# A change to a kernel

A Trainium2 kernel in Tile. Each change is traced through the code before it is run; then its result is given, and at the end why.

## The inputs

From the reference program:

~~~python
D_MODEL = 1024
BATCH = 1
SEQ = 512
DEPTH = 1
DEC_BATCH = 8
DEC_SEQ = 8
PAST_LEN = 4096
PAGE_SIZE = 128
CONV_W = 4
N_BRANCH = 3
EPS = 1e-6
RG_WIDTH = D_MODEL // 2
RG_BLOCKS = 8
RG_BLOCK = RG_WIDTH // RG_BLOCKS
RG_C = 8.0
S5_WIDTH = D_MODEL // 2
S5_GROUP = 16
S5_GROUPS = S5_WIDTH // S5_GROUP
S5_STATE = 64
GDN_HEADS = 4
GDN_DK = 128
GDN_DV = 128
GDN_QK = GDN_HEADS * GDN_DK
GDN_V = GDN_HEADS * GDN_DV
QKV_WIDTH = 2 * GDN_QK + GDN_V
GDN_CHUNK = 64
D_FF = ((8 * D_MODEL + 3 * 256 - 1) // (3 * 256)) * 256
N_IN = 2 * RG_WIDTH + S5_WIDTH + QKV_WIDTH + GDN_V + 2 * GDN_HEADS + N_BRANCH * D_MODEL
kernel_name = "hybrid_rglru_s5_gdn_decode_step"
_first_inputs = setup_inputs
_narrow_inputs = setup_inputs
~~~

## The kernel

This version passes the check below. Parts that the changes do not touch are left out, as marked.

~~~python
import math
from contextlib import ExitStack
import concourse.bass as bass
import concourse.tile as tile
from concourse import mybir
from concourse._compat import with_exitstack
F32 = mybir.dt.float32
F32R = mybir.dt.float32r
I32 = mybir.dt.int32
AF = mybir.ActivationFunctionType
OP = mybir.AluOpType
PSUM = bass.MemoryType.PSUM
DRAM = bass.MemoryType.DRAM
D = 1024
NT = 576
NP = 512
NB = 8
NTS = 8
NH = 288
# ... lines 20 to 22 left out
EPS = 1e-6
PADW = 3 + NP + NB * (3 + NTS)
CW = PADW - 3
SOFF = 3 + NP
# ... lines 27 to 32 stand in the diff
               ("rg_cw", 16), ("rg_cb", 4), ("rg_ba", 4), ("rg_bx", 4), ("rg_lam", 4), ("rg_h0", 32),
               ("glu_b", 4), ("gdn_cw", 48), ("nw", 1), ("a_log", 4), ("dt_b", 4),
               ("s5_d", 32), ("s5_are", 48), ("s5_aim", 48), ("s5_ldt", 48),
# ... lines 36 to 41 left out
for _k, _w in (("ident", 128), ("tri", 128), ("ones", 128), ("lvl", 7 * 128), ("tris", 64), ("bones", 64),
               ("bsel", 8), ("sgn", 2)):
    CON[_k] = (_n, _w)
    _n += _w
NCON = _n
IDX = {"rgx": 0, "rgg": 4, "u": 8, "q": 12, "k": 16, "v": 20, "z": 24, "gate": 28}
@with_exitstack
# ... lines 49 to 61 stand in the diff
        cnt[0] += 1
        return f"{s}_{cnt[0]}"
    def dump(name, ap):
        if dbg and name in dbg:
            SY.dma_start(dbg[name], ap)
# ... lines 67 to 69 left out
    def P(k):
        a, w = PAR[k]
        return par[:, a:a + w]
    def C(k):
        a, w = CON[k]
        return con[:, a:a + w]
    ident, tri, ones = C("ident"), C("tri"), C("ones")
    lvl = C("lvl").rearrange("p (l n) -> p l n", l=7)
    def small(sp, w, tag, dt=F32):
        return sp.tile([128, w], dt, name=nm(tag), tag=f"c_{tag}_{w}")
    def rsqrt_cols(sp, dst, src, n, pr, scale, eps, post=1.0):
# ... lines 81 to 85 left out
        V.tensor_scalar(v, src, scale, eps, op0=OP.mult, op1=OP.add)
        V.tensor_scalar(t, v.bitcast(I32), 1, None, op0=OP.logical_shift_right)
# ... lines 88 to 97 left out
        V.tensor_scalar(r, x, coefs[0], None, op0=OP.mult)
        for c in coefs[1:]:
            V.scalar_tensor_tensor(r, r, c, x, op0=OP.add, op1=OP.mult)
    def exp_cols(sp, dst, src, n, em1=None, alloc=None):
# ... lines 102 to 105 left out
        V.tensor_scalar(k, k, 12582912.0, None, op0=OP.subtract)
# ... lines 107 to 109 left out
        V.tensor_scalar(e.bitcast(I32), k, 127.0, 8388608.0, op0=OP.add, op1=OP.mult)
# ... lines 111 to 113 left out
        V.scalar_tensor_tensor(dst, r, 1.0, e, op0=OP.add, op1=OP.mult)
# ... lines 115 to 120 left out
        V.tensor_scalar(a, e, 2.0, None, op0=OP.add)
        V.reciprocal(a, a)
        V.tensor_tensor(z, e, a, op=OP.mult)
        V.tensor_tensor(a, z, z, op=OP.mult)
        horner(e, a, [1.0 / (2 * j + 1) for j in range(8, 0, -1)])
        V.scalar_tensor_tensor(z, e, 1.0, z, op0=OP.add, op1=OP.mult)
        V.tensor_scalar(a, src, 0.0, None, op0=OP.max)
        V.scalar_tensor_tensor(dst, z, 2.0, a, op0=OP.mult, op1=OP.add)
    KC = 4
    def wload(src, n):
        raw = wp.tile([128, n, 128], F32, name=nm("wr"), tag="wr", bufs=2)
        SY.dma_start(raw, src)
        out = []
        for a in range(0, n, KC):
# ... lines 135 to 142 stand in the diff
        n, k0 = len(x), 0
        for hi, lo, c in ws:
            for half in range(2):
                acc = ps[:, half, 0:NH]
                sl = slice(half * NH, half * NH + NH)
                for k in range(c):
                    xh, xl = x[k0 + k]
                    PE.matmul(acc, hi[:, k, :], xh[:, sl], start=k0 + k == 0, stop=False)
                    PE.matmul(acc, hi[:, k, :], xl[:, sl], start=False, stop=False)
                    PE.matmul(acc, lo[:, k, :], xh[:, sl], start=False, stop=k0 + k == n - 1)
            k0 += c
    def mmps(name="mm"):
        return psm.tile([128, 2, 512], F32, name=nm(name), tag="mm")
    def gemm(src, x, n=KT):
        w = wload(src, n)
        ps = mmps()
        mm3(ps, w, x)
        return ps
    def pv(ps):
        return ps[:, :, 0:NH]
    def tv(t):
        return t[:, 0:NT].rearrange("p (a n) -> p a n", a=2)
    def split(x, pool, tag, scale=None):
        if pool is None:
            hi, lo = T("brh", F32R)[:, :NT], T("brl", F32R)[:, :NT]
        else:
            hi = pool.tile([128, NT], F32R, name=nm(tag + "h"), tag=tag + "h")
            lo = pool.tile([128, NT], F32R, name=nm(tag + "l"), tag=tag + "l")
        if scale is None:
            S.activation(hi, x, AF.Copy)
            V.tensor_tensor(lo, x, hi.bitcast(F32), op=OP.subtract)
        else:
# ... lines 175 to 194 stand in the diff
            n *= d_
        v = t[:, 0:n]
        if len(dims) == 1:
            return v
        ax = "abcd"[:len(dims)]
        return v.rearrange("p (" + " ".join(ax) + ") -> p " + " ".join(ax),
                           **{a_: d_ for a_, d_ in zip(ax, dims)})
# ... lines 202 to 208 stand in the diff
    for k in range(KT):
        t = T("x")
        SY.dma_start(t[:, :NT], i["x"][:, k, :])
        xs.append(t)
        if k == 0:
            SY.dma_start(par, i["par"])
    ss = T("ss")
    for k in range(KT):
        if k == 0:
            S.activation(ss[:, :NT], xs[0][:, :NT], AF.Square)
        else:
            sq = T("sq")
            S.activation(sq[:, :NT], xs[k][:, :NT], AF.Square)
            V.tensor_tensor(ss[:, :NT], ss[:, :NT], sq[:, :NT], op=OP.add)
    rps = rows_of_rsqrt(cp, ss, 1.0 / D, EPS)
    h = []
    for k in range(KT):
        V.scalar_tensor_tensor(tv(xs[k]), tv(xs[k]), P("g_pre")[:, k:k + 1], pv(rps), op0=OP.mult, op1=OP.mult)
        h.append(split(xs[k][:, :NT], hp, "h"))
    def w_in(idx):
# ... lines 229 to 242 stand in the diff
    for n in range(5):
        w = 128 if n < 4 else 64
        PE.transpose(cps[:w, 8 * n:8 * n + 8], abr[0:8, 128 * n:128 * n + w], ident[0:8, 0:8])
    abc = cp.tile([128, 5, 8], F32, name="abcs")
# ... lines 247 to 251 left out
    V.tensor_scalar(beta, beta, 0.5, 0.5, op0=OP.mult, op1=OP.add)
# ... lines 253 to 264 left out
    for hd in range(4):
# ... lines 266 to 271 left out
    egl = cp.tile([128, 4, 4], F32, name="egl")
    S.activation(egl, cps[:, 32:48].rearrange("p (n c) -> p n c", c=4), AF.Exp)
    egls = cp.tile([128, 4, 8], F32, name="egls")
# ... lines 275 to 299 left out
        return y
    def two_part(t):
        return t[:, 0:NP], t[:, SOFF:SOFF + 11 * NB].rearrange("p (b t) -> p b t", t=11)[:, :, 0:NTS]
# ... lines 303 to 308 stand in the diff
        ps = w_in(IDX["u"] + m)
        u = T("u")
        uv = u[:, 0:NT].rearrange("p (j c) -> p j c", j=8)
# ... lines 312 to 318 stand in the diff
    NM = 4 * NS
    NE = NM + 80
    lt = {}
    for k in ("t1", "t2", "t3", "cr", "ci"):
        lt[k] = sp.tile([128, NS], F32, name="s5_" + k)
    are, aim = P("s5_are"), P("s5_aim")
    dts = sp.tile([128, NS], F32, name="s5_dt")
    exp_cols(sp, dts, P("s5_ldt"), NS)
    def S5T(name, *dims):
        return cut(sp5.tile([128, SW], F32, name=nm(name), tag="S"), dims)
# ... lines 329 to 334 left out
    exp_cols(sp, ee, ar, NM, em1=em, alloc=S5T)
    th = S5T("s5th", NE)
# ... lines 337 to 344 left out
    cs = S5T("s5cs", NE)
    V.tensor_scalar(nn, th, 2.0 / math.pi, 12582912.0, op0=OP.mult, op1=OP.add)
    V.tensor_scalar(nn, nn, 12582912.0, None, op0=OP.subtract)
# ... lines 348 to 352 left out
    V.tensor_tensor(x2, th, th, op=OP.mult)
    horner(sn, x2, [(-1.0) ** j / math.factorial(2 * j + 1) for j in range(5, 0, -1)])
    V.scalar_tensor_tensor(sn, sn, 1.0, th, op0=OP.add, op1=OP.mult)
    horner(cs, x2, [(-1.0) ** j / math.factorial(2 * j) for j in range(6, 0, -1)])
    V.tensor_scalar(th, nn, 0.25, 12582912.0, op0=OP.mult, op1=OP.add)
    V.tensor_scalar(th, th, 12582912.0, None, op0=OP.subtract)
    V.scalar_tensor_tensor(nn, th, -4.0, nn, op0=OP.mult, op1=OP.add)
    V.scalar_tensor_tensor(x2, nn, -1.0, nn, op0=OP.mult, op1=OP.min)
    V.scalar_tensor_tensor(nn, x2, 2.0, nn, op0=OP.add, op1=OP.mult)
    V.tensor_scalar(x2, x2, 1.0, None, op0=OP.add)
    t_ = S5T("s5t", NE)
    cm = S5T("s5cm", NE)
    V.tensor_tensor(t_, sn, nn, op=OP.mult)
    V.tensor_tensor(cm, cs, x2, op=OP.mult)
    V.tensor_tensor(cm, cm, t_, op=OP.subtract)
    V.scalar_tensor_tensor(cm, x2, -1.0, cm, op0=OP.add, op1=OP.add)
    V.tensor_tensor(t_, sn, x2, op=OP.mult)
    V.scalar_tensor_tensor(sn, cs, 1.0, nn, op0=OP.add, op1=OP.mult)
    V.tensor_tensor(sn, sn, t_, op=OP.add)
    V.tensor_scalar(cs, cm, 1.0, None, op0=OP.add)
# ... lines 373 to 376 left out
    V.tensor_tensor(dn, are, are, op=OP.mult)
    V.tensor_tensor(tq, aim, aim, op=OP.mult)
    V.tensor_tensor(dn, dn, tq, op=OP.add)
    V.reciprocal(dn, dn)
    V.tensor_tensor(lt["cr"], n1, are, op=OP.mult)
    V.tensor_tensor(tq, n2, aim, op=OP.mult)
    V.tensor_tensor(lt["cr"], lt["cr"], tq, op=OP.add)
    V.tensor_tensor(lt["cr"], lt["cr"], dn, op=OP.mult)
    V.tensor_tensor(n2, n2, are, op=OP.mult)
    V.tensor_tensor(n1, n1, aim, op=OP.mult)
    V.tensor_tensor(n2, n2, n1, op=OP.subtract)
# ... lines 388 to 391 left out
    for a in range(4):
        sl = slice(NS * a, NS * a + NS)
# ... lines 394 to 411 left out
    for a in range(6):
# ... lines 413 to 421 left out
        V.tensor_tensor(et[1][:, :, b:2 * b], e1, e2, op=OP.subtract)
    r8 = sp.tile([128, 16], F32, name="s5_r8")
    V.tensor_copy(r8, ee[:, NM - 16:NM])
    sgn = C("sgn")
# ... lines 426 to 445 stand in the diff
        V.tensor_tensor(bb[:, 0], bb[:, 0], t1, op=OP.add)
        V.tensor_tensor(t1, bc4[:, 0], col("ci"), op=OP.mult)
        V.tensor_tensor(bb[:, 1], bc4[:, 1], col("cr"), op=OP.mult)
        V.tensor_tensor(bb[:, 1], bb[:, 1], t1, op=OP.subtract)
        V.tensor_scalar(bc4[:, 2], bc4[:, 2], sgn[:, 1:2], None, op0=OP.mult)
        V.tensor_scalar(bc4[:, 3], bc4[:, 3], -1.0, None, op0=OP.mult)
        for a in range(2):
# ... lines 453 to 470 left out
            g_ = S5T("gm", 4, 128)
            gm.append(g_)
            tps = pss.tile([128, 4, 128], F32, name=nm("gtp"), tag="sm")
            for b_ in range(4):
                PE.transpose(tps[:, b_, :], bl[:, b_].rearrange("p d h -> p (d h)"), ident)
            S.activation(g_, tps, AF.Copy)
            kps = pss.tile([128, 4, 128], F32, name=nm("ktp"), tag="sm")
            for b_ in range(4):
                PE.matmul(kps[:, b_, :], brep[:, b_].rearrange("p d h -> p (d h)"),
# ... lines 480 to 486 stand in the diff
            xpv = xp[:, 0:288].rearrange("p (g c) -> p g c", c=72)
            for b_ in range(4):
                g = 2 * b_ + a
                PE.matmul(xpv[:, b_, :], gm[g // 4][:, g % 4, :], x[:, g, :], start=True, stop=True)
# ... lines 491 to 496 left out
        t1 = S5T("zt1", 4, 64)
        t2 = S5T("zt2", 4, 64)
        V.tensor_tensor(t1, er, Xr, op=OP.mult)
        V.tensor_tensor(t2, ei, Xi, op=OP.mult)
        V.tensor_tensor(z[:, 0], t1, t2, op=OP.subtract)
        t1 = S5T("zt1", 4, 64)
        t2 = S5T("zt2", 4, 64)
        V.tensor_tensor(t1, er, Xi, op=OP.mult)
        V.tensor_tensor(t2, ei, Xr, op=OP.mult)
        V.tensor_tensor(z[:, 1], t1, t2, op=OP.add)
        zs = S5T("zs", 2, 4, 64)
# ... lines 508 to 513 left out
        st = S5T("st", 8, 72)
        stv = st.rearrange("p (q e) c -> p e q c", e=2)
        G.memset(st[:, :, 0:1], 0.0)
        for ri in range(2):
            t1 = S5T("zt1", 4, 64)
# ... lines 519 to 522 left out
            for e in range(2):
                pr = slice(64 * e, 64 * e + 64)
# ... lines 525 to 528 left out
        for ri in range(2):
            t1 = sp.tile([128, 4, 8], F32, name=nm("ft1"), tag="ft1")
# ... lines 531 to 537 left out
        for a in range(2):
            yp = pss.tile([128, 512], F32, name=nm("s5yp"), tag="sm")
            ypv = yp[:, 0:288].rearrange("p (g c) -> p g c", c=72)
            for b_ in range(4):
                g = 4 * a + b_
                PE.matmul(ypv[:, b_, :], tm[:, g, :], x[:, g, :], start=True, stop=False)
                PE.matmul(ypv[:, b_, :], cl[g // 4][:, g % 4, 1:9, :].rearrange("p d h -> p (d h)"), st[:, g, :],
                          start=False, stop=True)
            V.tensor_tensor(y[:, 4 * a:4 * a + 4, :], y[:, 4 * a:4 * a + 4, :], ypv, op=OP.add)
        sq = S5T("s5sq", 8, 72)
# ... lines 548 to 554 stand in the diff
    softplus_cols(cp, spc, nl_, 4)
    rc = cp.tile([128, 4, 4], F32, name="rgc")
    V.tensor_scalar(rc[:, 0, :], spc, 2.0, None, op0=OP.mult)
    V.tensor_scalar(rc[:, 1, :], spc, -4.0, None, op0=OP.mult)
    V.tensor_scalar(rc[:, 2, :], P("rg_ba"), 0.5, None, op0=OP.mult)
    V.tensor_scalar(rc[:, 3, :], P("rg_bx"), 0.5, None, op0=OP.mult)
    hout = cp.tile([128, 4, 9], F32, name="hout")
    def gelu2(t, x, sq):
        S.activation(sq, x, AF.Square)
        V.tensor_scalar(sq, sq, 0.044715, 1.0, op0=OP.mult, op1=OP.add)
        V.tensor_tensor(sq, sq, x, op=OP.mult)
        S.activation(sq, sq, AF.Tanh, scale=math.sqrt(2.0 / math.pi))
        V.scalar_tensor_tensor(t, sq, 1.0, x, op0=OP.add, op1=OP.mult)
    def rg(m):
        ps = w_in(IDX["rgx"] + m)
# ... lines 570 to 593 stand in the diff
        V.tensor_scalar(a_, a_, -1.0, 1.0, op0=OP.mult, op1=OP.add)
        S.activation(th, th, AF.Sqrt)
        V.scalar_tensor_tensor(ti, ti, 1.0, xc[:, :NT], op0=OP.add, op1=OP.mult)
        V.scalar_tensor_tensor(th, a_, 1.0, th, op0=OP.add, op1=OP.mult)
        V.scalar_tensor_tensor(ti, ti, 0.5, th, op0=OP.mult, op1=OP.mult)
# ... lines 599 to 602 left out
        V.tensor_tensor(bv, bv, t8, op=OP.add)
        V.memset(av, 0.0)
        hh = T("rh")
        V.tensor_tensor_scan(hh[:, :NT], a_, ti, 0.0, op0=OP.mult, op1=OP.add)
        G.tensor_copy(hout[:, m, 0:1], hh[:, NP - 1:NP])
        G.tensor_copy(hout[:, m, 1:9], hh[:, NP:NT].rearrange("p (b t) -> p b t", t=NTS)[:, :, NTS - 1])
# ... lines 609 to 618 stand in the diff
            ps = w_in(IDX["gate"] + 8 * b + m)
            t = T("gt")
            S.activation(tv(t), pv(ps), AF.Tanh, scale=0.5)
            ps = mmps()
            mm3(ps, wload(i[name][m // 2][:, 4 * (m % 2):4 * (m % 2) + 4, :], 4), y)
            if not acc or len(acc) <= m:
                a = ap_.tile([128, NT], F32, name=nm("acc"), tag="acc")
                acc.append(a)
                dst = a
            else:
                dst = T("mt")
            if perm:
                for half in range(2):
                    f = lambda t_: t_[:, 0:NT].rearrange("p (c j) -> p j c", j=8)[:, 4 * half:4 * half + 4, :]
                    V.scalar_tensor_tensor(f(dst), f(t), 1.0, ps[:, half, 0:NH].rearrange("p (j c) -> p j c", j=4),
                                           op0=OP.add, op1=OP.mult)
            else:
# ... lines 636 to 659 stand in the diff
            pad = pad_in(ps, P("gdn_hist")[:, 24 * s:24 * s + 24], 4 + s)
            w = P("gdn_cw")[:, 4 * s:4 * s + 4]
            y = conv(pad, [w[:, a:a + 1] for a in range(4)], 0.0)
            t = T("sl")
            S.activation(t[:, :CW], y[:, :CW], AF.Tanh, scale=0.5)
            dst = kqe[:, 0, :] if nme == "k" else T(nme + "2")[:, :NT]
            tp_, ts_ = two_part(t)
            yp_, ys_ = two_part(y)
            V.scalar_tensor_tensor(dst[:, 0:NP], tp_, 1.0, yp_, op0=OP.add, op1=OP.mult)
            V.scalar_tensor_tensor(dst[:, NP:NT].rearrange("p (b t) -> p b t", t=NTS), ts_, 1.0, ys_,
                                   op0=OP.add, op1=OP.mult)
            out.append(dst)
# ... lines 672 to 699 stand in the diff
            return r
        kq = BB("kq", 2, NT)
        r = rows(cc[:, 0, :], ident)
# ... lines 703 to 719 stand in the diff
                            op0=OP.subtract, op1=OP.min)
        V.tensor_scalar(dts, rs[:64, 128:192], gc[:64, 4, hd:hd + 1], 0.0, op0=OP.subtract, op1=OP.min)
        S.activation(dt, dt, AF.Exp)
        S.activation(dts, dts, AF.Exp)
# ... lines 724 to 730 stand in the diff
                n = 2 * a + b
                sl = slice(128 * n, 128 * n + 128)
                PE.matmul(kp[:, b], k2[:, sl], kq[:, :, sl], start=True, stop=True)
            for b in range(2):
# ... lines 735 to 748 stand in the diff
                PE.transpose(tps[:, n, :], src[:, 128 * n:128 * n + 128], ident)
            V.tensor_tensor(dst[:, 0:4, :], tps, cl[:, 0:4, None].to_broadcast([128, 4, 128]), op=OP.mult)
        tps = pss.tile([128, 4, 128], F32, name=nm("tpss"), tag="sm")
# ... lines 752 to 774 stand in the diff
                    m = min(2, cnt_ - a)
                    pp = pss.tile([128, 2, 2, 128], F32, name=nm("pp"), tag="sm")
                    for b in range(m):
                        n = a + b
# ... lines 779 to 883 stand in the diff
    def post(psf, scale, eps, gname, alloc, emit):
        ss_, mx = None, []
        for m in range(8):
            ps = psf(m)
# ... lines 888 to 890 left out
            sq = T("sq")
# ... lines 892 to 896 left out
        rps = rows_of_rsqrt(tp, ss_, scale, eps)
# ... lines 898 to 912 left out
    ss = T("ss")
    for k in range(KT):
        if k == 0:
            S.activation(ss[:, :NT], x1[0], AF.Square)
        else:
            sq = T("sq")
            S.activation(sq[:, :NT], x1[k], AF.Square)
            V.tensor_tensor(ss[:, :NT], ss[:, :NT], sq[:, :NT], op=OP.add)
    rps = rows_of_rsqrt(tp, ss, 1.0 / D, EPS)
# ... lines 922 to 935 left out
        S.activation(tv(t), pv(pg), AF.Tanh, scale=0.5)
        V.scalar_tensor_tensor(tv(t), tv(t), 1.0, pv(pg), op0=OP.add, op1=OP.mult)
        V.tensor_tensor(tv(t), tv(t), pv(pu), op=OP.mult)
        act.append(split(t[:, :NT], fp, "f"))
    def down(m):
# ... lines 941 to 943 left out
        ps = mmps()
# ... lines 945 to 953 left out
def pack(inp):
# ... lines 955 to 957 left out
    cc = np.ascontiguousarray
# ... lines 959 to 975 left out
    wd = kt(g["ffn_w_down"][0])
    out["w_down"] = cc(wd)
    rw = np.zeros((4, 2, 128, 128), f)
# ... lines 979 to 1001 left out
    def lam(v):
        dup = np.tile(v.T, (2, 1))
        pr = v.reshape(16, 128).T
# ... lines 1005 to 1011 left out
    br, bi = (g[k][0].transpose(1, 0, 2) for k in ("s5_b_re", "s5_b_im"))
# ... lines 1013 to 1015 left out
    s0 = np.stack([g[k][0].reshape(8, 16, 128).transpose(2, 1, 0) for k in ("state_s5_re", "state_s5_im")], 1)
# ... lines 1017 to 1032 left out
    same = r[:, None] // 8 == r[None, :] // 8
# ... lines 1034 to 1042 left out
def unpack(r):
    import numpy as np
    cc = np.ascontiguousarray
# ... lines 1046 to 1050 left out
    s5 = r["s5"].transpose(1, 3, 2, 0).reshape(2, 9, 32, 64)
    gs = r["gdn_s"].transpose(2, 0, 1, 3)
    res = [y[:NP].reshape(1, NP, D), y[NP:].reshape(NB, NTS, D)]
    for sl in (slice(0, 1), slice(1, 9)):
        res += [a[sl][None] for a in (rgc, rgh, s5[0], s5[1], gdc, gs)]
    return tuple(cc(a) for a in res)
# ... lines 1057 to 1072 left out
~~~

## The check

Each version is built for the chip and then run in the instruction-level simulator with its race detector on. The run must end, and the outputs must be finite and agree with the reference within bounds. A version can fail by a data race, a semaphore race, a deadlock, NaN or inf, wrong values, a read of memory that it has not written, or a refusal by the build. The simulator fills memory that was never written with NaN and refuses most reads of bytes that still belong to an earlier tile. Tile gives a tile its slot at its first write; tiles of one tag take their slots in the order in which the code first writes them, while other ready work may be reordered; a deadlock over slots is found when the kernel is built.

## Change 1, to the kernel above

~~~diff
--- before.py
+++ after.py
@@ -27,6 +27,7 @@
 TW = 608
 BW = 1152
 SW = 576
+HIPRI = 20000
 PAR = {}
 _n = 0
 for _k, _w in (("g_pre", 8), ("g_post", 8), ("g_preff", 8), ("g_postff", 8),
@@ -49,13 +50,14 @@
 def hybrid_step(ctx: ExitStack, tc: tile.TileContext, i, o, dbg=None):
     nc = tc.nc
     V, S, G, PE, SY = nc.vector, nc.scalar, nc.gpsimd, nc.tensor, nc.sync
+    DQ = nc.sync
     const = ctx.enter_context(tc.tile_pool(name="const", bufs=1))
     wp = ctx.enter_context(tc.tile_pool(name="wp", bufs=4))
     hp = ctx.enter_context(tc.tile_pool(name="hp", bufs=8))
     ap_ = ctx.enter_context(tc.tile_pool(name="accp", bufs=8))
     tp = ctx.enter_context(tc.tile_pool(name="tp", bufs=1))
     psm = ctx.enter_context(tc.tile_pool(name="psm", bufs=2, space=PSUM))
-    pss = ctx.enter_context(tc.tile_pool(name="pss", bufs=4, space=PSUM))
+    pss = ctx.enter_context(tc.tile_pool(name="pss", bufs=3, space=PSUM))
     dr = ctx.enter_context(tc.tile_pool(name="dr", bufs=1, space=DRAM))
     cnt = [0]
     def nm(s):
@@ -135,8 +137,9 @@
             c = min(KC, n - a)
             hi = wp.tile([128, c, 128], F32R, name=nm("wh"), tag="wh")
             lo = wp.tile([128, c, 128], F32R, name=nm("wl"), tag="wl")
-            S.activation(hi, raw[:, a:a + c, :], AF.Copy)
-            V.tensor_tensor(lo, raw[:, a:a + c, :], hi.bitcast(F32), op=OP.subtract)
+            with tc.high_priority(offset=HIPRI):
+                S.activation(hi, raw[:, a:a + c, :], AF.Copy)
+                V.tensor_tensor(lo, raw[:, a:a + c, :], hi.bitcast(F32), op=OP.subtract)
             out.append((hi, lo, c))
         return out
     def mm3(ps, ws, x):
@@ -175,20 +178,28 @@
             S.activation(hi, x, AF.Copy, scale=scale)
             V.scalar_tensor_tensor(lo, x, scale, hi.bitcast(F32), op0=OP.mult, op1=OP.subtract)
         return hi, lo
-    def rows_of_rsqrt(sp, ss, scale, eps):
+    def rows_of_rsqrt(sp, ss, scale, eps, small_=False):
         cps = pss.tile([128, 512], F32, name=nm("cps"), tag="sm")
         for b in range(6):
             PE.matmul(cps[:96, b:b + 1], ss[:, 96 * b:96 * b + 96], ones[:, 0:1], start=True, stop=True)
         rc = small(sp, 6, "rs_o")
         rsqrt_cols(sp, rc[:96], cps[:96, 0:6], 6, 96, scale, eps)
-        rps = psm.tile([128, 2, 512], F32, name=nm("rows"), tag="mm")
+        if small_:
+            rps = [sr("rows"), sm("rows")]
+        else:
+            full = mmps("rows")
+            rps = [full[:, 0], full[:, 1]]
         for b in range(6):
             a, c = divmod(b, 3)
-            PE.matmul(rps[:, a, 96 * c:96 * c + 96], rc[:96, b:b + 1].to_broadcast([96, 128]), ident[:96, :96],
+            PE.matmul(rps[a][:, 96 * c:96 * c + 96], rc[:96, b:b + 1].to_broadcast([96, 128]), ident[:96, :96],
                       start=True, stop=True)
-        return rps
+        return rps if small_ else full
     def T(name, dt=F32):
         return tp_cur[0].tile([128, TW], dt, name=nm(name), tag="T")
+    def sr(name):
+        return pss.tile([128, 512], F32, name=nm(name), tag="sr", bufs=1)
+    def sm(name):
+        return pss.tile([128, 512], F32, name=nm(name), tag="sm")
     def cut(t, dims):
         n = 1
         for d_ in dims:
@@ -202,7 +213,7 @@
     def TT(name, *dims):
         return cut(T(name), dims)
     mix = ExitStack()
-    tp1 = mix.enter_context(tc.tile_pool(name="tp1", bufs=19))
+    tp1 = mix.enter_context(tc.tile_pool(name="tp1", bufs=17))
     cp = mix.enter_context(tc.tile_pool(name="cp", bufs=1))
     tp_cur = [tp1]
     xs = []
@@ -229,14 +240,17 @@
         return gemm(i["w_in"][idx], h)
     wab = cp.tile([128, 8, 8], F32, name="wab")
     SY.dma_start(wab, i["w_ab"])
-    abh = wp.tile([128, 8, 128], F32R, name="abh", tag="abh", bufs=1)
-    abl = wp.tile([128, 8, 128], F32R, name="abl", tag="abl", bufs=1)
-    G.memset(abh.bitcast(F32), 0.0)
-    G.memset(abl.bitcast(F32), 0.0)
-    V.tensor_copy(abh[:, :, 0:8], wab)
-    V.tensor_tensor(abl[:, :, 0:8], wab, abh[:, :, 0:8].bitcast(F32), op=OP.subtract)
-    ps = psm.tile([128, 2, 512], F32, name="abps", tag="mm")
-    mm3(ps, [(abh[:, 0:4], abl[:, 0:4], 4), (abh[:, 4:8], abl[:, 4:8], 4)], h)
+    wab_s = []
+    for a in range(0, 8, KC):
+        hi = wp.tile([128, KC, 128], F32R, name=nm("abh"), tag="wh")
+        lo = wp.tile([128, KC, 128], F32R, name=nm("abl"), tag="wl")
+        G.memset(hi.bitcast(F32), 0.0)
+        G.memset(lo.bitcast(F32), 0.0)
+        V.tensor_copy(hi[:, :, 0:8], wab[:, a:a + KC, :])
+        V.tensor_tensor(lo[:, :, 0:8], wab[:, a:a + KC, :], hi[:, :, 0:8].bitcast(F32), op=OP.subtract)
+        wab_s.append((hi, lo, KC))
+    ps = mmps("abps")
+    mm3(ps, wab_s, h)
     abr = T("abr")
     S.activation(tv(abr)[0:8], pv(ps)[0:8], AF.Copy)
     cps = pss.tile([128, 512], F32, name="abc", tag="sm")
@@ -303,6 +317,9 @@
     ph1 = ExitStack()
     sp = ph1.enter_context(tc.tile_pool(name="sp", bufs=1))
     sp5 = ph1.enter_context(tc.tile_pool(name="sp5", bufs=14))
+    rp = ph1.enter_context(tc.tile_pool(name="rp", bufs=3))
+    def R(name):
+        return rp.tile([128, NT], F32, name=nm(name), tag="R")
     us = dr.tile([512, 8, 72], F32, name="us")
     ys = dr.tile([512, 8, 72], F32, name="ys")
     def s5_u(m):
@@ -312,7 +329,7 @@
         for half in range(2):
             S.activation(uv[:, :, 36 * half:36 * half + 36], ps[:, half, 0:NH].rearrange("p (c j) -> p j c", j=8),
                          AF.Copy)
-        SY.dma_start(us[128 * m:128 * m + 128].rearrange("p j c -> p (j c)"), u[:, :NT])
+        DQ.dma_start(us[128 * m:128 * m + 128].rearrange("p j c -> p (j c)"), u[:, :NT])
     for m in range(4):
         s5_u(m)
     NS = 48
@@ -426,20 +443,20 @@
     s5o = sp.tile([128, 2, 16, 9], F32, name="s5o")
     def s5_group(m):
         g0 = 8 * m
-        s0p = sp.tile([128, 2, 4, 8], F32, name=nm("s0p"), tag="s0p")
-        SY.dma_start(s0p, i["s5_s0p"][m])
+        s0p = sp.tile([128, 2, 4, 8], F32, name=nm("s0p"), tag="s0p", bufs=2)
+        DQ.dma_start(s0p, i["s5_s0p"][m])
         x = S5T("s5x", 8, 72)
         for j in range(8):
-            SY.dma_start(x[16 * j:16 * j + 16], us[128 * m:128 * m + 128, j, :].rearrange("(g h) c -> h g c", h=16))
-        tm = sp.tile([128, 8, 128], F32, name=nm("tm"), tag="tm")
-        km = sp.tile([128, 8, 128], F32, name=nm("km"), tag="km")
+            DQ.dma_start(x[16 * j:16 * j + 16], us[128 * m:128 * m + 128, j, :].rearrange("(g h) c -> h g c", h=16))
+        tm = sp.tile([128, 8, 128], F32, name=nm("tm"), tag="tm", bufs=2)
+        km = sp.tile([128, 8, 128], F32, name=nm("km"), tag="km", bufs=2)
         G.memset(tm, 0.0)
         gm, cl = [], []
         bc4 = S5T("bc4", 4, 8, 16)
-        SY.dma_start(bc4, i["s5_bc"][m])
+        DQ.dma_start(bc4, i["s5_bc"][m])
         col = lambda k: lt[k][:, g0:g0 + 8, None].to_broadcast([128, 8, 16])
-        bb = sp.tile([128, 2, 8, 16], F32, name=nm("bb"), tag="bb")
-        t1 = sp.tile([128, 8, 16], F32, name=nm("bt1"), tag="bt1")
+        bb = sp.tile([128, 2, 8, 16], F32, name=nm("bb"), tag="bb", bufs=2)
+        t1 = sp.tile([128, 8, 16], F32, name=nm("bt1"), tag="bt1", bufs=2)
         V.tensor_scalar(bc4[:, 1], bc4[:, 1], sgn[:, 0:1], None, op0=OP.mult)
         V.tensor_tensor(t1, bc4[:, 0], col("cr"), op=OP.mult)
         V.tensor_tensor(bb[:, 0], bc4[:, 1], col("ci"), op=OP.mult)
@@ -480,7 +497,7 @@
                           c_[:, b_, 0:8, :].rearrange("p d h -> p (d h)"), start=True, stop=True)
             S.activation(km[:, e4, :], kps, AF.Copy)
         for j in range(8):
-            SY.dma_start(tm[16 * j:16 * j + 16, :, 16 * j:128], km[16 * j:16 * j + 16, :, 0:128 - 16 * j])
+            DQ.dma_start(tm[16 * j:16 * j + 16, :, 16 * j:128], km[16 * j:16 * j + 16, :, 0:128 - 16 * j])
         X = S5T("X", 2, 4, 72)
         for a in range(2):
             xp = pss.tile([128, 512], F32, name=nm("xp"), tag="sm")
@@ -548,7 +565,7 @@
         fl2 = lambda t_: t_.rearrange("p a c -> p (a c)")
         gelu2(fl2(y), fl2(y), fl2(sq))
         for j in range(8):
-            SY.dma_start(ys[128 * m:128 * m + 128, j, :].rearrange("(g h) c -> h g c", h=16), y[16 * j:16 * j + 16])
+            DQ.dma_start(ys[128 * m:128 * m + 128, j, :].rearrange("(g h) c -> h g c", h=16), y[16 * j:16 * j + 16])
     spc = cp.tile([128, 4], F32, name="spc")
     nl_ = cp.tile([128, 4], F32, name="nlam")
     V.tensor_scalar(nl_, P("rg_lam"), -1.0, None, op0=OP.mult)
@@ -570,24 +587,24 @@
         pad = pad_in(ps, P("rg_hist")[:, 24 * m:24 * m + 24], m)
         w = P("rg_cw")[:, 4 * m:4 * m + 4]
         y = conv(pad, [w[:, a:a + 1] for a in range(4)], P("rg_cb")[:, m:m + 1])
-        xc = T("xc")
+        xc = R("xc")
         yp_, ys_ = two_part(y)
         G.tensor_copy(xc[:, 0:NP], yp_)
         G.tensor_copy(xc[:, NP:NT].rearrange("p (b t) -> p b t", t=NTS), ys_)
         gts = []
         rgw = cp.tile([128, 2, 128], F32, name=nm("rgw"), tag="rgw", bufs=2)
-        SY.dma_start(rgw, i["rg_w"][:, 2 * m:2 * m + 2, :])
+        DQ.dma_start(rgw, i["rg_w"][:, 2 * m:2 * m + 2, :])
         for a in range(2):
-            gps = psm.tile([128, 2, 512], F32, name=nm("gps"), tag="mm")
+            t = R("rgt")
             for half in range(2):
-                PE.matmul(gps[:, half, 0:NH], rgw[:, a, :], xc[:, NH * half:NH * half + NH],
-                          start=True, stop=True)
-            t = T("rgt")
-            S.activation(tv(t), pv(gps), AF.Tanh, scale=0.5, bias=rc[:, 2 + a, m:m + 1])
+                hs = slice(NH * half, NH * half + NH)
+                gps = sr("gps")
+                PE.matmul(gps[:, 0:NH], rgw[:, a, :], xc[:, hs], start=True, stop=True)
+                S.activation(t[:, hs], gps[:, 0:NH], AF.Tanh, scale=0.5, bias=rc[:, 2 + a, m:m + 1])
             gts.append(t[:, :NT])
         tr, ti = gts
         a_ = T("ra")[:, :NT]
-        th = T("rth")[:, :NT]
+        th = tr
         S.activation(a_, tr, AF.Exp, scale=rc[:, 1, m:m + 1], bias=rc[:, 1, m:m + 1])
         S.activation(th, tr, AF.Tanh, scale=rc[:, 0, m:m + 1], bias=rc[:, 0, m:m + 1])
         V.scalar_tensor_tensor(a_, a_, 1.0, th, op0=OP.add, op1=OP.mult)
@@ -609,10 +626,10 @@
         ps = w_in(IDX["rgg"] + m)
         gx_ = T("rgx")
         S.activation(tv(gx_), pv(ps), AF.Copy)
-        sq = T("rsq")
+        sq = R("rsq")
         gelu2(gx_[:, :NT], gx_[:, :NT], sq[:, :NT])
         V.tensor_tensor(hh[:, :NT], hh[:, :NT], gx_[:, :NT], op=OP.mult)
-        return split(hh[:, :NT], None, "br")
+        return hh
     acc = []
     def merge(name, b, y, perm=False, ms=range(8)):
         for m in ms:
@@ -636,24 +653,47 @@
                 V.scalar_tensor_tensor(tv(dst), tv(t), 1.0, pv(ps), op0=OP.add, op1=OP.mult)
             if dst is not acc[m]:
                 G.tensor_tensor(acc[m], acc[m], dst[:, :NT], op=OP.add)
-    rg_y = []
+    hb = cp.tile([128, 4], F32, name="hb")
+    V.tensor_scalar(hb, P("glu_b"), 0.5, None, op0=OP.mult)
+    def s5_glu():
+        yl, yg = [], []
+        for m in range(4):
+            t = T("yg")
+            DQ.dma_start(t[:, :NT], ys[128 * m:128 * m + 128].rearrange("p j c -> p (j c)"))
+            yl.append(split(t[:, :NT], None, "br"))
+        for m in range(4):
+            ps = mmps()
+            mm3(ps, wload(i["glu_w"][m // 2][:, 4 * (m % 2):4 * (m % 2) + 4, :], 4), yl)
+            t = T("glt")
+            S.activation(tv(t), pv(ps), AF.Tanh, scale=0.25, bias=hb[:, m:m + 1])
+            y = T("yg")
+            yh, yo = yl[m]
+            G.tensor_tensor(y[:, :NT], yh.bitcast(F32), yo.bitcast(F32), op=OP.add)
+            V.scalar_tensor_tensor(y[:, :NT], t[:, :NT], 1.0, y[:, :NT], op0=OP.add, op1=OP.mult)
+            yg.append(y)
+        return [split(t[:, :NT], None, "br", scale=0.5) for t in yg]
+    rg_h = []
     for m in range(4):
         s5_group(m)
-        rg_y.append(rg(m))
-    SY.dma_start(o["s5"], s5o)
-    SY.dma_start(o["rg_h"], hout)
+        rg_h.append(rg(m))
+    DQ.dma_start(o["s5"], s5o)
+    DQ.dma_start(o["rg_h"], hout)
+    rg_y = [split(t[:, :NT], None, "br") for t in rg_h]
     merge("rg_wo", 0, rg_y)
     ph1.close()
     ph2 = ExitStack()
     gp = ph2.enter_context(tc.tile_pool(name="gp", bufs=1))
-    bp = ph2.enter_context(tc.tile_pool(name="bp", bufs=4))
+    bp = ph2.enter_context(tc.tile_pool(name="bp", bufs=2))
+    g5 = ph2.enter_context(tc.tile_pool(name="g5", bufs=5))
     def BB(name, *dims):
         return cut(bp.tile([128, BW], F32, name=nm(name), tag="B"), dims)
+    def GG(name, *dims):
+        return cut(g5.tile([128, NT], F32, name=nm(name), tag="G"), dims)
     def gdn_qkv(hd):
         out = []
-        kqe = gp.tile([128, 2, NT], F32, name=nm("kqe"), tag="kqe", bufs=2)
-        cols = gp.tile([128, 2, 5], F32, name=nm("rcol"), tag="rcol", bufs=2)
-        sqp = pss.tile([128, 512], F32, name=nm("sqp"), tag="sm")
+        kqe = gp.tile([128, 2, NT], F32, name=nm("kqe"), tag="kqe", bufs=3)
+        cols = gp.tile([128, 2, 5], F32, name=nm("rcol"), tag="rcol", bufs=3)
+        sqs = []
         for j, nme in enumerate(("q", "k", "v")):
             ps = w_in(IDX[nme] + hd)
             s = 4 * j + hd
@@ -672,28 +712,33 @@
             if j < 2:
                 sq = T("sq")
                 S.activation(sq[:, :NT], dst, AF.Square)
-                for n in range(5):
-                    wd = 128 if n < 4 else 64
-                    PE.matmul(sqp[:wd, 8 * j + n:8 * j + n + 1], sq[:, 128 * n:128 * n + wd], ones[:, 0:1],
-                              start=True, stop=True)
-        cs = gp.tile([128, 2, 5], F32, name=nm("csq"), tag="csq", bufs=2)
+                sqs.append(sq)
+        sqp = sm("sqp")
+        for j in range(2):
+            for n in range(5):
+                wd = 128 if n < 4 else 64
+                PE.matmul(sqp[:wd, 8 * j + n:8 * j + n + 1], sqs[j][:, 128 * n:128 * n + wd], ones[:, 0:1],
+                          start=True, stop=True)
+        cs = gp.tile([128, 2, 5], F32, name=nm("csq"), tag="csq", bufs=3)
         V.memset(cs[:, :, 4:5], 1.0)
         V.tensor_copy(cs[:, :, 0:4], sqp[:, 0:16].rearrange("p (j n) -> p j n", n=8)[:, :, 0:4])
         V.tensor_copy(cs[:64, :, 4:5], sqp[:64, 0:16].rearrange("p (j n) -> p j n", n=8)[:, :, 4:5])
         rsqrt_cols(gp, cols.rearrange("p a b -> p (a b)"), cs.rearrange("p a b -> p (a b)"), 10, 128, 1.0, 4 * EPS)
         V.tensor_scalar(cols[:, 0, :], cols[:, 0, :], 128.0 ** -0.5, None, op0=OP.mult)
         return out[0], kqe, out[2], cols
-    def gdn_prep(hd, q2, kqe, v2, cols):
+    def gdn_prep(hd, st_):
+        q2, kqe, v2, cols = gdn_qkv(hd)
+        yield
         k2 = kqe[:, 0, :]
         rq, rk = cols[:, 0, :], cols[:, 1, :]
         bt = beta[:, :, hd]
-        cc = gp.tile([128, 4, 5], F32, name=nm("cc"), tag="cc", bufs=2)
+        cc = gp.tile([128, 4, 5], F32, name=nm("cc"), tag="cc", bufs=3)
         V.tensor_tensor(cc[:, 0, :], bt, rk, op=OP.mult)
         V.scalar_tensor_tensor(cc[:, 1, :], egc[:, :, hd], -1.0, cc[:, 0, :], op0=OP.mult, op1=OP.mult)
         V.tensor_tensor(cc[:, 2, :], kdc[:, :, hd], rk, op=OP.mult)
         V.tensor_scalar(cc[:, 3, :], bt, 0.5, None, op0=OP.mult)
         def rows(src, rhs):
-            r = pss.tile([128, 512], F32, name=nm("rw"), tag="sm")
+            r = sm("rw")
             for n in range(4):
                 PE.matmul(r[:, 128 * n:128 * n + 128], src[:, n:n + 1].to_broadcast([128, 128]), rhs,
                           start=True, stop=True)
@@ -703,17 +748,17 @@
         V.tensor_tensor(kq[:, 0, 0:NP], k2[:, 0:NP], r, op=OP.mult)
         r = rows(rq, ident)
         V.tensor_tensor(kq[:, 1, 0:NP], q2[:, 0:NP], r, op=OP.mult)
-        rs = pss.tile([128, 512], F32, name=nm("rws"), tag="sm")
+        rs = sm("rws")
         for a, (src, rhs) in enumerate(((cc[:64, 0, 4:5], ident[:64, :64]), (rq[:64, 4:5], ident[:64, :64]),
                                         (gcl[:64, 4, hd:hd + 1], C("tris")[:64]))):
             PE.matmul(rs[:, 64 * a:64 * a + 64], src.to_broadcast([64, 128]), rhs, start=True, stop=True)
         V.tensor_tensor(kq[:, 0, NP:], k2[:, NP:], rs[:, 0:64], op=OP.mult)
         V.tensor_tensor(kq[:, 1, NP:], q2[:, NP:], rs[:, 64:128], op=OP.mult)
         gb = rows(gcl[:, 0:4, hd], tri)
-        eg = T("eg")
+        eg = GG("eg", NT)
         S.activation(eg[:, 0:NP], gb, AF.Exp)
         S.activation(eg[:, NP:NT], rs[:, 128:192], AF.Exp)
-        dt = TT("dt", 4, 128)
+        dt = GG("dt", 4, 128)
         dts = gp.tile([64, 64], F32, name=nm("dts"), tag="dts")
         for n in range(4):
             V.tensor_scalar(dt[:, n, :], gb[:, 128 * n:128 * n + 128], gc[:, n, hd:hd + 1], 0.0,
@@ -724,7 +769,8 @@
         G.tensor_tensor(dt, dt, tri[:, None, :].to_broadcast([128, 4, 128]), op=OP.mult)
         G.tensor_tensor(dts, dts, C("tris")[:64], op=OP.mult)
         V.tensor_tensor(kqe[:, 1, :], kq[:, 1, :], eg[:, :NT], op=OP.mult)
-        nq = gp.tile([128, 4, 2, 128], F32, name=nm("nq"), tag="nq", bufs=2)
+        yield
+        nq = gp.tile([128, 4, 2, 128], F32, name=nm("nq"), tag="nq", bufs=3)
         for a in range(2):
             kp = pss.tile([128, 2, 2, 128], F32, name=nm("kp"), tag="sm")
             for b in range(2):
@@ -735,14 +781,15 @@
                 n = 2 * a + b
                 V.scalar_tensor_tensor(nq[:, n], kp[:, b], rk[:, n:n + 1],
                                        dt[:, n, None, :].to_broadcast([128, 2, 128]), op0=OP.mult, op1=OP.mult)
-        nqs = gp.tile([64, 2, 64], F32, name=nm("nqs"), tag="nqs", bufs=2)
-        kp = pss.tile([128, 512], F32, name=nm("kps"), tag="sm")
+        nqs = gp.tile([64, 2, 64], F32, name=nm("nqs"), tag="nqs", bufs=3)
+        kp = sm("kps")
         kpv = kp[:64, 0:128].rearrange("p (a n) -> p a n", a=2)
         PE.matmul(kpv, k2[:, NP:NT], kq[:, :, NP:NT], start=True, stop=True)
         V.scalar_tensor_tensor(nqs, kpv, rk[:64, 4:5], dts[:, None, :].to_broadcast([64, 2, 64]),
                                op0=OP.mult, op1=OP.mult)
-        vb = gp.tile([128, 5, 128], F32, name=nm("vb"), tag="vb", bufs=2)
-        kd = gp.tile([128, 5, 128], F32, name=nm("kd"), tag="kd", bufs=2)
+        yield
+        vb = gp.tile([128, 5, 128], F32, name=nm("vb"), tag="vb", bufs=3)
+        kd = gp.tile([128, 5, 128], F32, name=nm("kd"), tag="kd", bufs=3)
         for dst, src, cl in ((vb, v2, cc[:, 3, :]), (kd, k2, cc[:, 2, :])):
             tps = pss.tile([128, 4, 128], F32, name=nm("tps"), tag="sm")
             for n in range(4):
@@ -752,23 +799,26 @@
         for a, (dst, src, cl) in enumerate(((vb, v2, cc[:, 3, :]), (kd, k2, cc[:, 2, :]))):
             PE.transpose(tps[:64, a, :], src[:, NP:NT], ident)
             V.tensor_scalar(dst[:64, 4, :], tps[:64, a, :], cl[:64, 4:5], None, op0=OP.mult)
+        st_.update(kqe=kqe, cc=cc, nq=nq, nqs=nqs, vb=vb, kd=kd)
+    def gdn_inv(st_):
         def invert(nmat, cnt_, w, levels, tagp):
-            tu = gp.tile([128, 4, 2, 128], F32, name=nm("tu"), tag="tu", bufs=2) if w == 128 else gp.tile([w, cnt_, 2, w], F32, name=nm("stu"), tag="stu", bufs=2)
+            tu = gp.tile([128, 4, 2, 128], F32, name=nm("tu"), tag="tu", bufs=1) if w == 128 else gp.tile([w, cnt_, 2, w], F32, name=nm("stu"), tag="stu", bufs=2)
             mk = lambda l: lvl[:w, l, None, :w].to_broadcast([w, cnt_, w])
-            nl = TT("nl", 4, 128) if w == 128 else gp.tile([w, cnt_, w], F32, name=nm("snl"), tag="snl", bufs=2)
+            nl = GG("nl", 4, 128) if w == 128 else gp.tile([w, cnt_, w], F32, name=nm("snl"), tag="snl", bufs=2)
             G.tensor_tensor(nl, nmat, mk(0), op=OP.mult)
             V.tensor_tensor(tu[:, :, 1, :], ident[:w, None, :w].to_broadcast([w, cnt_, w]), nl, op=OP.subtract)
             tps = pss.tile([128, 4, 128], F32, name=nm("tut"), tag="sm")
             for n in range(cnt_):
                 PE.transpose(tps[:w, n, :w], tu[:, n, 1, :], ident[:w, :w])
             S.activation(tu[:, :, 0, :], tps[:w, 0:cnt_, :w], AF.Copy)
+            yield
             for l in range(1, levels):
-                nl = TT("nl", 4, 128) if w == 128 else gp.tile([w, cnt_, w], F32, name=nm("snl"), tag="snl", bufs=2)
+                nl = GG("nl", 4, 128) if w == 128 else gp.tile([w, cnt_, w], F32, name=nm("snl"), tag="snl", bufs=2)
                 G.tensor_tensor(nl, nmat, mk(l), op=OP.mult)
                 yp = pss.tile([128, 4, 128], F32, name=nm("yp"), tag="sm")
                 for n in range(cnt_):
                     PE.matmul(yp[:w, n, :w], nl[:, n, :], tu[:, n, 0, :], start=True, stop=True)
-                y = TT("iy", 4, 128) if w == 128 else gp.tile([w, cnt_, w], F32, name=nm("sy"), tag="sy", bufs=2)
+                y = GG("iy", 4, 128) if w == 128 else gp.tile([w, cnt_, w], F32, name=nm("sy"), tag="sy", bufs=2)
                 S.activation(y, yp[:w, 0:cnt_, :w], AF.Copy)
                 last = l == levels - 1
                 for a in range(0, cnt_, 2):
@@ -779,105 +829,114 @@
                         if not last:
                             PE.matmul(pp[:w, b, 0, :w], tu[:, n, 1, :], y[:, n, :], start=True, stop=True)
                         PE.matmul(pp[:w, b, 1, :w], y[:, n, :], tu[:, n, 1, :], start=True, stop=True)
-                    f = 1 if last else 0
-                    V.tensor_tensor(tu[:, a:a + m, f:2, :], tu[:, a:a + m, f:2, :], pp[:w, 0:m, f:2, :w],
-                                    op=OP.subtract)
-            return tu
-        tu = invert(nq[:, :, 0, :], 4, 128, 7, "p")
-        tus = invert(nqs[:, None, 0, :], 1, 64, 3, "s")
-        return cc, nq, nqs, vb, kd, tu, tus
-    def gdn_run(hd, kqe, cc, nq, nqs, vb, kd, tu, tus):
+                    if last:
+                        V.tensor_tensor(nmat[:, a:a + m, :], tu[:, a:a + m, 1, :], pp[:w, 0:m, 1, :w],
+                                        op=OP.subtract)
+                    else:
+                        V.tensor_tensor(tu[:, a:a + m], tu[:, a:a + m], pp[:w, 0:m, :, :w], op=OP.subtract)
+                yield
+        yield from invert(st_["nq"][:, :, 0, :], 4, 128, 7, "p")
+        yield from invert(st_["nqs"][:, None, 0, :], 1, 64, 3, "s")
+    def gdn_run(hd, st_):
+        kqe, cc, nq, nqs, vb, kd = (st_[k] for k in ("kqe", "cc", "nq", "nqs", "vb", "kd"))
         so = BB("so", 9, 128)
-        s0 = BB("s0", 8, 128)
-        SY.dma_start(s0, i["gdn_s0"][hd])
+        s0 = so[:, 1:9, :]
+        DQ.dma_start(s0, i["gdn_s0"][hd])
         st = so[:, 0, :]
         oo = T("oo")
-        op_ = pss.tile([128, 4, 128], F32, name=nm("op"), tag="sm")
         for n in range(4):
             sl = slice(128 * n, 128 * n + 128)
+            w = sr("stp")
             if n:
-                zp = pss.tile([128, 512], F32, name=nm("zp"), tag="sm")
-                PE.matmul(zp[:, 0:128], kqe[:, 0, sl], st, start=True, stop=True)
+                PE.matmul(w[:, 0:128], kqe[:, 0, sl], st, start=True, stop=True)
                 r = gp.tile([128, 128], F32, name=nm("rr"), tag="rr", bufs=2)
-                V.scalar_tensor_tensor(r, zp[:, 0:128], cc[:, 1, n:n + 1], vb[:, n, :], op0=OP.mult, op1=OP.add)
+                V.scalar_tensor_tensor(r, w[:, 0:128], cc[:, 1, n:n + 1], vb[:, n, :], op0=OP.mult, op1=OP.add)
             else:
                 r = vb[:, 0, :]
-            vp = pss.tile([128, 512], F32, name=nm("vp"), tag="sm")
-            PE.matmul(vp[:, 0:128], tu[:, n, 1, :], r, start=True, stop=True)
+            PE.matmul(w[:, 128:256], nq[:, n, 0, :], r, start=True, stop=True)
             vn = gp.tile([128, 128], F32, name=nm("vn"), tag="vn", bufs=2)
-            S.activation(vn, vp[:, 0:128], AF.Copy)
+            S.activation(vn, w[:, 128:256], AF.Copy)
+            PE.matmul(w[:, 256:384], kd[:, n, :], vn, start=True, stop=True)
             if n:
-                PE.matmul(op_[:, n, :], st, kqe[:, 1, sl], start=True, stop=False)
-            PE.matmul(op_[:, n, :], vn, nq[:, n, 1, :], start=n == 0, stop=True)
-            PE.matmul(vp[:, 128:256], kd[:, n, :], vn, start=True, stop=True)
+                PE.matmul(w[:, 384:512], st, kqe[:, 1, sl], start=True, stop=False)
+            PE.matmul(w[:, 384:512], vn, nq[:, n, 1, :], start=n == 0, stop=True)
             if n:
-                V.scalar_tensor_tensor(st, st, egl[:, n, hd:hd + 1], vp[:, 128:256], op0=OP.mult, op1=OP.add)
+                V.scalar_tensor_tensor(st, st, egl[:, n, hd:hd + 1], w[:, 256:384], op0=OP.mult, op1=OP.add)
             else:
-                V.tensor_copy(st, vp[:, 128:256])
-        S.activation(oo[:, 0:NP], op_.rearrange("p a b -> p (a b)"), AF.Copy)
-        zq = pss.tile([128, 8, 2, 8], F32, name=nm("zq"), tag="sm")
+                V.tensor_copy(st, w[:, 256:384])
+            S.activation(oo[:, sl], w[:, 384:512], AF.Copy)
+            yield
+        zq = sr("zq")
+        zqv = zq[:, 0:128].rearrange("p (b a t) -> p b a t", b=8, a=2)
         for b in range(8):
             c0 = NP + 8 * b
-            PE.matmul(zq[:, b], s0[:, b, :], kqe[:, :, c0:c0 + 8], start=True, stop=True)
+            PE.matmul(zqv[:, b], s0[:, b, :], kqe[:, :, c0:c0 + 8], start=True, stop=True)
+        G.tensor_tensor(s0, s0, egls[:, hd, :, None].to_broadcast([128, 8, 128]), op=OP.mult)
         zt = gp.tile([128, 2, 8, 8], F32, name=nm("zt"), tag="zt")
-        S.activation(zt, zq.rearrange("p b a t -> p a b t"), AF.Copy)
-        zp = pss.tile([128, 512], F32, name=nm("zps"), tag="sm")
-        PE.transpose(zp[:64, 0:128], zt[:, 0].rearrange("p b t -> p (b t)"), ident)
+        S.activation(zt, zqv.rearrange("p b a t -> p a b t"), AF.Copy)
+        PE.transpose(zq[:64, 128:256], zt[:, 0].rearrange("p b t -> p (b t)"), ident)
         r = gp.tile([64, 128], F32, name=nm("rrs"), tag="rrs")
-        V.scalar_tensor_tensor(r, zp[:64, 0:128], cc[:64, 1, 4:5], vb[:64, 4, :], op0=OP.mult, op1=OP.add)
-        vp = pss.tile([128, 512], F32, name=nm("vps"), tag="sm")
-        PE.matmul(vp[:64, 0:128], tus[:, 0, 1, :], r, start=True, stop=True)
+        V.scalar_tensor_tensor(r, zq[:64, 128:256], cc[:64, 1, 4:5], vb[:64, 4, :], op0=OP.mult, op1=OP.add)
+        PE.matmul(zq[:64, 256:384], nqs[:, 0, :], r, start=True, stop=True)
         vn = gp.tile([64, 128], F32, name=nm("vns"), tag="vns")
-        S.activation(vn, vp[:64, 0:128], AF.Copy)
-        PE.matmul(vp[:, 128:192], vn, nqs[:, 1, :], start=True, stop=True)
-        V.tensor_tensor(oo[:, NP:NT], vp[:, 128:192], zt[:, 1].rearrange("p b t -> p (b t)"), op=OP.add)
-        vm = BB("vm", 8, 128)[:64]
-        G.tensor_tensor(vm, vn[:, None, :].to_broadcast([64, 8, 128]),
-                        C("bsel")[:64, :, None].to_broadcast([64, 8, 128]), op=OP.mult)
-        G.tensor_tensor(so[:, 1:9, :], s0, egls[:, hd, :, None].to_broadcast([128, 8, 128]), op=OP.mult)
+        S.activation(vn, zq[:64, 256:384], AF.Copy)
+        PE.matmul(zq[:, 384:448], vn, nqs[:, 1, :], start=True, stop=True)
+        V.tensor_tensor(oo[:, NP:NT], zq[:, 384:448], zt[:, 1].rearrange("p b t -> p (b t)"), op=OP.add)
+        yield
         for a in range(2):
-            up = pss.tile([128, 4, 128], F32, name=nm("up"), tag="sm")
-            PE.matmul(up, kd[:64, 4, :], vm[:, 4 * a:4 * a + 4, :], start=True, stop=True)
-            V.tensor_tensor(so[:, 1 + 4 * a:5 + 4 * a, :], so[:, 1 + 4 * a:5 + 4 * a, :], up, op=OP.add)
-        SY.dma_start(o["gdn_s"][hd], so)
-        return oo
+            vm = GG("vm", 4, 128)[:64]
+            G.tensor_tensor(vm, vn[:, None, :].to_broadcast([64, 4, 128]),
+                            C("bsel")[:64, 4 * a:4 * a + 4, None].to_broadcast([64, 4, 128]), op=OP.mult)
+            up = sr("up")
+            PE.matmul(up, kd[:64, 4, :], vm, start=True, stop=True)
+            V.tensor_tensor(so[:, 1 + 4 * a:5 + 4 * a, :], so[:, 1 + 4 * a:5 + 4 * a, :],
+                            up.rearrange("p (b d) -> p b d", b=4), op=OP.add)
+            yield
+        DQ.dma_start(o["gdn_s"][hd], so)
+        st_["oo"] = oo
     def gdn_out(hd, oo):
+        t = zs[hd]
+        sq = T("sq")
+        S.activation(sq[:, :NT], oo[:, :NT], AF.Square)
+        rps = rows_of_rsqrt(gp, sq, 1.0 / 128, EPS, small_=True)
+        for a in range(2):
+            hs = slice(NH * a, NH * a + NH)
+            V.scalar_tensor_tensor(oo[:, hs], oo[:, hs], P("nw"), rps[a][:, 0:NH], op0=OP.mult, op1=OP.mult)
+        V.tensor_tensor(oo[:, :NT], oo[:, :NT], t[:, :NT], op=OP.mult)
+        return split(oo[:, :NT], None, "br")
+    def z_gate(hd):
         ps = w_in(IDX["z"] + hd)
-        t = T("zt")
+        t = T("zs")
         S.activation(tv(t), pv(ps), AF.Tanh, scale=0.5)
         V.scalar_tensor_tensor(tv(t), tv(t), 1.0, pv(ps), op0=OP.add, op1=OP.mult)
-        sq = T("sq")
-        S.activation(sq[:, :NT], oo[:, :NT], AF.Square)
-        rps = rows_of_rsqrt(gp, sq, 1.0 / 128, EPS)
-        V.scalar_tensor_tensor(tv(oo), tv(oo), P("nw"), pv(rps), op0=OP.mult, op1=OP.mult)
-        V.tensor_tensor(oo[:, :NT], oo[:, :NT], t[:, :NT], op=OP.mult)
-        return split(oo[:, :NT], None, "br")
-    hb = cp.tile([128, 4], F32, name="hb")
-    V.tensor_scalar(hb, P("glu_b"), 0.5, None, op0=OP.mult)
-    def s5_glu():
-        yg, yl = [], []
-        for m in range(4):
-            t = T("yg")
-            SY.dma_start(t[:, :NT], ys[128 * m:128 * m + 128].rearrange("p j c -> p (j c)"))
-            yg.append(t)
-            yl.append(split(t[:, :NT], None, "br"))
-        for m in range(4):
-            ps = mmps()
-            mm3(ps, wload(i["glu_w"][m // 2][:, 4 * (m % 2):4 * (m % 2) + 4, :], 4), yl)
-            t = T("glt")
-            S.activation(tv(t), pv(ps), AF.Tanh, scale=0.25, bias=hb[:, m:m + 1])
-            V.scalar_tensor_tensor(yg[m][:, :NT], t[:, :NT], 1.0, yg[m][:, :NT], op0=OP.add, op1=OP.mult)
-        return [split(t[:, :NT], None, "br", scale=0.5) for t in yg]
-    oos = []
-    for hd in range(4):
-        q2, kqe, v2, cols = gdn_qkv(hd)
-        pr = gdn_prep(hd, q2, kqe, v2, cols)
-        oos.append(gdn_run(hd, kqe, *pr))
-        if hd == 0:
+        zs.append(t)
+    def weave(*gens):
+        gens = list(gens)
+        while gens:
+            for g_ in list(gens):
+                try:
+                    next(g_)
+                except StopIteration:
+                    gens.remove(g_)
+    zs, gdn_y = [], []
+    hs_ = [{} for _ in range(4)]
+    for step in range(6):
+        gens = []
+        if 0 <= step - 2:
+            gens.append(gdn_run(step - 2, hs_[step - 2]))
+        if 0 <= step - 1 < 4:
+            gens.append(gdn_inv(hs_[step - 1]))
+        if step < 4:
+            gens.append(gdn_prep(step, hs_[step]))
+        weave(*gens)
+        if step == 0:
             s5_y = s5_glu()
+        elif step < 3:
+            merge("s5_wo", 1, s5_y, perm=True, ms=range(4 * step - 4, 4 * step))
+        if step >= 2:
+            z_gate(step - 2)
+            gdn_y.append(gdn_out(step - 2, hs_[step - 2]["oo"]))
     SY.dma_start(o["cst"], cst)
-    merge("s5_wo", 1, s5_y, perm=True)
-    gdn_y = [gdn_out(hd, oos[hd]) for hd in range(4)]
     merge("gdn_wo", 2, gdn_y)
     ph2.close()
     mh = [split(acc[m], hp, "h") for m in range(8)]
~~~

### Trace

1. The hunks in order.
   - `HIPRI` is a new constant.
   - `DQ = nc.sync`; the `pss` pool goes from 4 to 3 buffers.
   - `wload` wraps its two split instructions in `tc.high_priority`.
   - `rows_of_rsqrt` gains `small_`; `sr` (tag "sr", one buffer) and `sm` are new.
   - `tp1` goes from 19 to 17.
   - `abh`/`abl` move to tags "wh"/"wl".
   - New pool `rp` (3 x [128,576]).
   - `s5_group`: tags s0p, tm, km, bb, bt1 doubled.
   - `rg`: `xc`, `rgt`, `rsq` in R; `th = tr`; gates through `sr`; returns `hh`.
   - `s5_glu` moves and rebuilds y from hi+lo.
   - `bp` 4 to 2, new `g5` of 5, gp tags at 3, `tu` at 1.
   - `gdn_prep`, `gdn_inv`, `gdn_run` become generators woven over six steps; the inverse lands in `nq`/`nqs`; `s0` aliases `so`.

2. PSUM banks. `psm` has one tag of [128,2,512] F32, two banks, two buffers: 4 banks. `pss` is 3 ("sm") + 1 ("sr") = 4. The total is 8 of 8. Fits exactly.

3. SBUF. In phase 2: tp1 -4864, abh/abl -8192, bp -9216, g5 +11520, kqe +4608, nq +4096, nqs +512, vb and kd +5120, tu -4096, cols/csq/cc about +160. The net is about -350 bytes against the passing phase 2. In phase 1: -13056 + 6912 (rp) + 9984 (tm, km 4096 each; bb 1024; bt1 512; s0p 256) = +3840. Printed tiles of phase 1 sum to roughly 190 KiB of about 208; several `sp` tiles stand in left-out lines, so the total cannot be formed.

4. `abh` under "wh". Each trip covers 4 K-tiles: `G.memset(hi.bitcast(F32), 0.0)` writes all of [128,4,128], then columns 0:8 are filled from `wab[:, a:a+KC, :]`. `mm3` gets tuples (hi, lo, 4) with k0 = 0, 4. Two of four slots are used, and the tag keeps its first-write order even against high-priority splits. Every byte read was written.

5. `rg`. R order per m: xc, rgt, rgt, rsq in three slots. `rsq` needs xc's slot; xc's last printed reader is `V.scalar_tensor_tensor(ti, ti, 1.0, xc...)`, which needs no later R tile. Does `th = tr` lose a value? `S.activation(a_, tr, AF.Exp...)` precedes the in-place Tanh, and no printed line reads tr afterwards. `gps` covers columns 0:288 then 288:576 of `t`, each copied out before the one "sr" slot recurs. `hh` holds one T slot per m, four in all; the splits then add 8, giving 12 of 17.

6. `s5_glu`. The yl splits hold 8 T; glt and three yg bring 12. The final splits take slots after the m = 3 matmuls, which end yl's use. The rebuild `yh + yo` uses the hi and remainder that the matmul relies on. Closed.

7. T slots at the tightest place, step 2. `s5_y` (8) stays until `merge(... ms=range(4, 8))` after the weave. `run(0)` takes oo: 9. `prep(2)`, first section: q2 and two sq: 12; for v, pad and y make 14, then y, sl, v2 make 15. Could it exceed 17? Only with several temporaries in `conv`, whose body is left out. `sqs` end at the `sqp` matmuls, which need no T tile. At step 5 the count is gdn_y 8 + oo + zs + sq, well under.

8. Other tags in the weave. B has 2 slots: kq0, kq1, so0, kq2, so1, kq3... so0 waits for kq0, whose readers are all in `prep(0)`; so1 needs so0 or kq2 ended, both earlier in the code. G has 5: nl, iy, eg, dt and vm, at most four together; dt ends in section 3 of prep with `nq`. `nq(3)` at step 3 waits for `nq(0)`, whose last reader is `run(0)` at step 2. kqe, cc, vb, kd follow the same three-deep span. `sm` peaks at r, rs, gb in one section: three, and rs ends inside that section. No cycle shows. Lines 253 to 264 and 266 to 271 are left out.

9. Inverse in `nq`. At l = 6 the line `G.tensor_tensor(nl, nmat, mk(l), ...)` reads all of nmat before either `V.tensor_tensor(nmat[:, a:a + m, :], tu[..., 1, :], pp...)`; Tile orders the write after the read. The result equals the old `tu[:, :, 1, :]`. `run` reads `nq[:, n, 0, :]` a step later and `nq[:, n, 1, :]` is untouched. For `nqs`, levels = 3 and cnt_ = 1 give m = 1. Right.

10. Accumulation in `w`. Does another start in this bank fall inside the group on 384:512? The Trainium skill's PSUM page says `first_mm` clears bits of the whole 2 KiB bank. Code order for n = 1: 0:128, 128:256, 256:384, then `st` with `start=True, stop=False` and directly `vn` with `start=False`. Nothing stands between. Could the scheduler hoist the `st` matmul ahead? Both write one tile's bank on TensorE, and Tile gives such pairs queue order. DVE and ACT reads of the bank are serialized by its bank tracking. For n = 0 the single matmul has start True. The group survives.

11. State. `s0 = so[:, 1:9, :]` is loaded, read by the eight zq matmuls, then scaled in place by GpSimd, then `up` is added for rows 1:5 and 5:9, then the DMA. Row 0 is first written by `V.tensor_copy(st, w[:, 256:384])` and read at n = 1. GpSimd touches SBUF only. `zq` columns 0:128, 128:256, 256:384, 384:448 are disjoint complete groups.

12. `PE.matmul(up, kd[:64, 4, :], vm, ...)`: up is [128,512], vm [64,4,128]. Is this a shape refusal? Element counts agree, 512 columns in one bank; the operand is legal on the hardware. Whether the builder wants matching ranks is not shown; this remains a risk.

13. Weave bounds. run for steps 2..5, inv 1..4, prep 0..3; `gdn_inv` and `gdn_run` read `st_` keys that the weaves of earlier steps completed. `st_["oo"]` is set before `gdn_out`; `zs[step - 2]` was just appended. `s5_wo` covers ms 0..3 and 4..7. `rows_of_rsqrt(small_=True)` writes 3 x 96 = 288 columns in each of two banks and reads 0:288. Complete.

14. Weighing: no certain fault was found. The unproved places are phase-1 space, the rank of `up`, and the left-out `conv` and `abc` slots. The riskiest new access is the inverse written over `nq` while `nl` is drawn from it, closed by the line order in step 9; the shared bank `w` is closed by the adjacent pair in step 10. The forecast is a pass.

Verdict before the run: it passes the check (chance of passing: 70 in 100).

### Result

The version passed the check.

## Why change 1 passed

A near version deadlocked:

~~~text
DeadlockException: Deadlock detected!
Tile rth_191_1162 (needed by I-1164, InstActivation from kernel.py::609) is waiting for a slot of tag 'R' of pool 'rp' (bufs=3); all of that tag's slots are held by ra_190_1161, rgt_184_1147, rgt_187_1154.
Tile rgw_405_2231 (needed by I-2232, InstDMACopy from kernel.py::596) is waiting for a slot of tag 'rgw' of pool 'cp' (bufs=2); all of that tag's slots are held by rgw_257_1507, rgw_331_1869.
Tile mm_273_1551 (needed by I-1552, InstMatmult from kernel.py::153) is waiting for a slot of tag 'mm' of pool 'psm' (bufs=2); all of that tag's slots are held by mm_199_1189, mm_253_1442.
[cut]
~~~

From that version to this one:

~~~diff
--- before.py
+++ after.py
@@ -604,6 +604,6 @@
             gts.append(t[:, :NT])
         tr, ti = gts
-        a_ = R("ra")[:, :NT]
-        th = R("rth")[:, :NT]
+        a_ = T("ra")[:, :NT]
+        th = tr
         S.activation(a_, tr, AF.Exp, scale=rc[:, 1, m:m + 1], bias=rc[:, 1, m:m + 1])
         S.activation(th, tr, AF.Tanh, scale=rc[:, 0, m:m + 1], bias=rc[:, 0, m:m + 1])
~~~

The easiest place to break is tag "R" of `rp`, with three slots. Each `rg` call writes `xc` and two `rgt` tiles, then `rsq`. The lines that keep it right are `a_ = T("ra")[:, :NT]` and `th = tr`: no fourth or fifth R tile is needed while the gates live. `xc` ends at `V.scalar_tensor_tensor(ti, ti, 1.0, xc[:, :NT], ...)`, which needs no new R slot, so `rsq` finds one. Running `Tanh` in place is safe because `Exp` has already read `tr` into `a_` in code order, and Tile orders that write after the read.

In the near version `ra` and `rth` were R tiles. The message says `rth_191_1162` waits while `ra_190_1161`, `rgt_184_1147` and `rgt_187_1154` hold all three; `ra` has likely taken `xc`'s slot. `tr` cannot be released before the `Tanh` that reads it, and that `Tanh` is I-1164, the instruction needing `rth`. `ra` and `ti` are read by later lines that need `th`. Nothing can release a slot. The "rgw" and "mm" waits likely follow from the stalled `rg`. The rule, from the task's statement and the message: a tile takes its slot at its first write and keeps it until its last use. Tile found this while building, so no program existed.

On a chip. No chip run of this version is shown, and a pass in the simulator leaves that open.

The trace in hindsight. Step 5 decided it: it listed R as `xc`, `rgt`, `rgt`, `rsq` over three slots, though it tested `th = tr` only for a lost value, not as the slot saving it is.

Step 6, "which end yl's use", is false: the `G.tensor_tensor` rebuild, printed after that `mm3`, still reads `yl[3]`.

Step 7, "gdn_y 8 + oo + zs + sq", is false: three earlier heads give 6 while `sq` lives; the fourth split makes 8.

Step 5, "giving 12 of 17", overcounts: each `hh` ends at the `lo` of its own split, so the four `hh` and all eight split tiles are never held together.

Steps 3, 7 and 8 leaned on left-out lines. The pass settles the doubts over phase-1 space, `up`'s rank, `conv` and `abc`.

To carry over. When temporaries move to a small pool, list the tiles live at each first write; an instruction that reads the last use of one tile and first-writes another of the same tag needs a spare slot, or must run in place.
